# A change to a kernel

A Trainium2 kernel in raw Bass. Each change is traced through the code before it is run; then its result is given, and at the end why.

## The inputs

From the reference program:

~~~python
D_MODEL = 1024
BATCH = 1
SEQ = 256
DEPTH = 2
HGRN_HEADS = 8
HGRN_EXPAND = 128
HGRN_VDIM = 128
HGRN_KEY_WIDTH = HGRN_HEADS * HGRN_EXPAND
HGRN_VAL_WIDTH = HGRN_HEADS * HGRN_VDIM
HGRN_SCALE = HGRN_EXPAND ** -0.5
CHUNK = 64
F_MIN = 1e-6
CONV_CH = D_MODEL
CONV_K = 3
D_FF = 2816
N_EXPERTS = 8
TOP_K = 2
EPS = 1e-6
N_DENSE = (DEPTH + 1) // 2
N_MOE = DEPTH // 2
IN_SPLITS = (HGRN_KEY_WIDTH, HGRN_KEY_WIDTH, HGRN_VAL_WIDTH, HGRN_VAL_WIDTH,
             CONV_CH, CONV_CH, CONV_CH, D_MODEL, D_MODEL)
IN_WIDTH = sum(IN_SPLITS)
N_BRANCH = 4
BRANCH_W = 256
GM_GROUPS = 4
GM_CHUNK = 128
GM_GD = BRANCH_W // GM_GROUPS
POOL_WINDOWS = (2, 4, 8, 16)
POOL_GD = BRANCH_W // len(POOL_WINDOWS)
ATT_HEADS = 4
ATT_HD = BRANCH_W // ATT_HEADS
IDX_HEADS = 4
IDX_HD = 32
TOPK_MAX = 256
Q_BLOCK = 128
REL_BUCKETS = 32
REL_MAX_DIST = 128
CONV_K_2 = 31
IN_COLS = 2 * BRANCH_W + 4 * BRANCH_W + IDX_HEADS * IDX_HD + IDX_HD + IDX_HEADS + 2 * BRANCH_W + N_BRANCH * D_MODEL
def setup_inputs(seed=0):
    out = dict(first_inputs(seed))
    for name, value in second_inputs(seed + 1).items():
        if name != "x":
            out[name + "_2"] = value
    return out
def setup_inputs(seed=0):
    import zlib
    import numpy as np
    out = dict(_drawn_inputs(seed))
    spreads = {}
    factors = {'lower_bounds': 2.685, 'gm_v_g_2': 3.052, 'conv_ln_b_2': 4.691, 'conv_b_2': 3.182}
    for name, (base, spread) in spreads.items():
        noise = np.random.default_rng([zlib.crc32(name.encode()), seed]).standard_normal(out[name].shape)
        drawn = base * np.exp(spread * noise) if base else spread * noise
        out[name] = __import__('jax').numpy.asarray(drawn.astype(out[name].dtype))
    for name, factor in factors.items():
        out[name] = (out[name] * factor).astype(out[name].dtype)
    return out
~~~

## The kernel

This version passes the check below. Parts that the changes do not touch are left out, as marked.

~~~python
from contextlib import ExitStack, contextmanager
import numpy as np
import concourse.bass as bass
from concourse import mybir
F32 = mybir.dt.float32
F32R = mybir.dt.float32r
U8 = mybir.dt.uint8
I32 = mybir.dt.int32
ALU = mybir.AluOpType
ACT = mybir.ActivationFunctionType
AX = mybir.AxisListType.X
P = 128
S = 256
NT = S // P
D = 1024
KT = D // P
# ... lines 17 to 23 left out
CW = 512
# ... lines 25 to 30 left out
HALF = SLAB // 2
# ... lines 32 to 49 left out
class Tiles:
# ... lines 51 to 53 left out
        self.made, self.count, self.events, self.known = {}, {}, {}, known
# ... lines 55 to 59 left out
    def up(self, name, event=None, n=1):
        s = self.prefix + name
        self.count[s] = self.count.get(s, 0) + n
        if event:
            self.events[event] = (s, self.count[s])
        return self.sem(s), n
    def at(self, event):
        s, v = self.known.get(event, (None, 1)) if self.known is not None else ("first_pass", 1)
        assert s, event
        return self.sem(s), v
    def now(self, name):
        s = self.prefix + name
        return self.sem(s), self.count[s]
# ... lines 73 to 89 left out
    def memory(self):
# ... lines 91 to 93 left out
        self.XH = self.sb("XH", [P, KT, S], F32R)
        self.XL = self.sb("XL", [P, KT, S], F32R)
# ... lines 96 to 115 left out
        self.Z, self.GH, self.GL, self.SG, self.GN, self.GH_, self.GL_ = (z[n] for n in ("Z", "GH", "GL", "SG", "GN", "GH_", "GL_"))
        self.SG_, self.GN_, self.XEH, self.XEL, self.PM, self.PT, self.YH = (z[n] for n in ("SG_", "GN_", "XEH", "XEL", "PM", "PT", "YH"))
        self.LT, self.CVH, self.CVL = z["LT"], z["CVH"], z["CVL"]
        self.YL, self.GB, self.mo, self.Z2, self.HP, self.CA, self.CB, self.QT = (z[n] for n in ("YL", "GB", "mo", "Z2", "HP", "CA", "CB", "QT"))
        self.KTT, self.QI, self.LG, self.SCO, self.WRK, self.m8 = (z[n] for n in ("KTT", "QI", "LG", "SCO", "WRK", "m8"))
        self.X = self.sb("X", [P, NT, D])
        self.XN = self.sb("XN", [P, NT, D])
# ... lines 123 to 147 left out
        self.ident = self.sb("ident", [P, P])
# ... lines 149 to 152 left out
        self.ps = self.stack.enter_context(self.nc.psum_tensor("ps", [P, 8, CW], F32))
# ... lines 154 to 162 left out
    def seg(self, s):
        return self.Z[:, s * SEG:(s + 1) * SEG].rearrange("p (g t c) -> p g t c", g=2, t=NT)
    def conv_out(self):
        return self.Z[:, SCU * SEG:(SCU + 1) * SEG].rearrange("p (n c) -> p n c", c=S)
    def conv_in(self, n):
        at = (SQ if n % 2 == 0 else SF) * SEG
        return self.Z[:, at:at + 2 * CW].rearrange("p (i c) -> p i c", i=2)
    def head(self, s, h):
        at = s * SEG + (h // 4) * (NT * CW) + (h % 4) * P
        return self.Z[:, at:at + CW + P].rearrange("p (a c) -> p a c", c=P)[:, 0:5:4, :]
    def decays(self, b):
        return self.XN[:].rearrange("p t (l c) -> p t l c", l=8) if b == 0 else self.E1[:]
# ... lines 175 to 177 left out
    def skewed(self, h, t):
        at = S - P * t
        return self.skew[h, at:at + P * (2 * S - 1)].rearrange("(p l) -> p l", p=P)[:, 0:S]
class Engine:
    def __init__(self, eng, k):
# ... lines 183 to 188 stand in the diff
        return (self.n + self.shift) % RAW
    @contextmanager
    def again(self):
        kept = self.n
        self.n, self.shift, self.limit = 0, MOE_BASE, NE * FF_SLABS + LEAD
# ... lines 194 to 196 left out
def first_groups(l):
    return [(SF, 0), (SF, 1), (SQ, 0), (SQ, 1), (SV, 0), (SV, 1)]
def first_event(l, s, g):
    return f"m{l}.{'fvq'[s]}{g}"
UP, OVER = (2, 3, 6, 7), (4, 5, 6, 7)
# ... lines 202 to 207 stand in the diff
def probs(k):
    return k.XN[:].rearrange("p t d -> p (t d)").rearrange("p (s h q) -> p s h q", s=2, h=4)
def flat(v):
    return v.rearrange("p a b -> p (a b)")
class Sync(Engine):
    def slabs(self, upto, base=0):
        sp, k = self.eng, self.k
        while self.n < upto:
# ... lines 216 to 218 left out
            for h in range(2):
                part = slice(h * HALF, (h + 1) * HALF)
                sp.dma_start(k.raw[:, slot, part], k.a["W"][base + self.n, :, part]).then_inc(k.of(f"land{slot}{h}"), 16)
            self.n += 1
    def program(self):
        sp, k = self.eng, self.k
        for t in range(NT):
            for h in range(2):
                part = slice(h * CW, (h + 1) * CW)
                sp.dma_start(k.X[:, t, part], k.a["x"][t * P:(t + 1) * P, part]).then_inc(*k.up(f"d_x{t}{h}", f"x{t}{h}", 16))
# ... lines 229 to 239 left out
        for t in range(NT):
            sp.wait_ge(*k.at(f"g21p.out{t}1"))
            sp.dma_start(k.out[t * P:(t + 1) * P, :], k.X[:, t, :]).then_inc(*k.up("d_out", "stored", 16))
        sp.wait_ge(*k.at("stored"))
class Scalar(Engine):
    def hi(self, count=1):
        act, k = self.eng, self.k
        for _ in range(count):
            if self.n == self.limit:
                return
            slot, at = self.slot(), self.place_of()
            if self.n >= RING:
                act.wait_ge(k.of("pe_slab"), self.n - RING + 1)
            for h in range(2):
                part = slice(h * HALF, (h + 1) * HALF)
                act.wait_ge(k.of(f"land{at}{h}"), 16 * (self.n // RAW + 1))
                act.activation(k.whi[:, slot, part], k.raw[:, at, part], ACT.Copy).then_inc(*k.up("act_hi"))
            self.n += 1
    def turned(self, tag, gain, n=KT, at=0, bank0=0, into=None):
        act, k = self.eng, self.k
        for b in range(n // 2):
            bank, j = k.ps[:, bank0 + b, :], at + 2 * b
            act.wait_ge(*k.at(f"{tag}.tp{b}"))
            if gain is None:
                act.activation((into or k.XH)[:, j:j + 2, :], bank.rearrange("p (a b) -> p a b", a=2), ACT.Copy).then_inc(*k.up("act_split", f"{tag}{b}.h"))
                continue
            act.activation(k.XH[:, j, :], bank[:, 0:S], ACT.Copy, scale=gain(2 * b))
            act.activation(k.XH[:, j + 1, :], bank[:, S:], ACT.Copy, scale=gain(2 * b + 1)).then_inc(*k.up("act_split", f"{tag}{b}.h"))
    def split_tile(self, tag, t, gain):
        act, k = self.eng, self.k
# ... lines 270 to 277 stand in the diff
        self.eng.activation(k.rooted, k.eps, ACT.Sqrt)
    def norm_in(self, tag, gain):
        act, k = self.eng, self.k
        self.split_tile(tag, 0, gain)
        if self.finish:
            self.finish(1)
            self.finish = None
        self.hi()
        self.early = 0 if tag == "m0.n" else 1
        self.split_tile(tag, 1, gain)
        for t in range(NT):
            act.activation(k.XN[:, t, :], k.X[:, t, :], ACT.Square, accum_out=k.ss[:, t:t + 1]).then_inc(*k.up("act_step"))
        act.wait_ge(*k.now("act_step"))
        act.activation(k.rsin, k.ss, ACT.Sqrt, scale=1.0 / D, bias=k.eps).then_inc(*k.up("act_step", f"{tag}.rms"))
    def hi_pair(self):
        self.hi(2 - self.early)
        self.early = 0
    def first_group(self, l, n):
        act, k = self.eng, self.k
        T, (s, g) = f"m{l}.", first_groups(l)[n]
# ... lines 298 to 301 left out
        if s == SF:
# ... lines 303 to 306 left out
            if g == 0:
                act.wait_ge(*k.now("act_step"))
# ... lines 309 to 315 left out
    def late_group(self, T, it, j):
        act, k = self.eng, self.k
        n = 3 * it + j
        bank = 2 * (n % 2)
# ... lines 320 to 322 left out
        act.activation(to[:, 1], src[:, 1], ACT.Copy, scale=k.rsin[:, 1:2]).then_inc(*k.up("act_evac", f"{T}ev{j}.{it}"))
    def head_inputs(self, T, it):
        act, k = self.eng, self.k
        for b in range(2):
# ... lines 327 to 332 left out
            act.activation(k.LFH[:, b], k.head(SF, 2 * it + b), ACT.Copy).then_inc(*k.up("act_split", f"{T}lfh{b}.{it}"))
# ... lines 334 to 336 left out
            act.activation(stage[:, 0, 2:4, :], k.head(SQ, 2 * it + b), ACT.Copy, scale=HGRN_SCALE).then_inc(*k.up("act_split", f"{T}qs{b}.{it}"))
    def head_turned(self, T, it):
        act, k = self.eng, self.k
        for b in range(2):
            act.wait_ge(*k.at(f"{T}tq{b}.{it}"))
            act.activation(k.KQ[:, b], k.ps[:, 4 + b, :], ACT.Copy).then_inc(*k.up("act_evac", f"{T}kq{b}.{it}"))
# ... lines 343 to 349 left out
    def head_cross(self, T, it):
        act, k = self.eng, self.k
        for b in range(2):
# ... lines 353 to 355 left out
            act.activation(k.SC[:, b], k.ps[:, 4 + b, 0:P], ACT.Copy).then_inc(*k.up("act_split", f"{T}sx{b}.{it}"))
    def head_out(self, T, it):
        act, k = self.eng, self.k
        for b in range(2):
            h = 2 * it + b
            act.wait_ge(*k.at(f"{T}av{b}.{it}"))
            act.activation(k.head(SV, h), k.ps[:, 6 + b, 0:2 * P].rearrange("p (t c) -> p t c", t=NT), ACT.Copy).then_inc(*k.up("act_step"))
            for t in range(NT):
                col = 8 * (h // 4) + 4 * t + h % 4
                act.wait_ge(*k.now("act_step"))
                act.activation(k.SC[:, b], k.ps[:, 6 + b, t * P:(t + 1) * P], ACT.Square, accum_out=k.oss[:, col:col + 1]).then_inc(*k.up("act_step", f"{T}o{b}.{it}"))
    def conv_turned(self, T, n, bank):
# ... lines 368 to 371 left out
        act.activation(k.conv_in(n), k.ps[:, bank:bank + 2, :], ACT.Copy).then_inc(*k.up("act_evac", f"{T}c{n}.in"))
    def conv_split(self, T, g):
        act, k = self.eng, self.k
        act.wait_ge(*k.at(f"{T}c{2 * g + 1}.y"))
        act.activation(k.CVH[:, 4 * g:4 * g + 4, :], k.conv_out()[:, 4 * g:4 * g + 4, :], ACT.Copy).then_inc(*k.up("act_split", f"{T}cv{g}.h"))
    def mixer1(self, l):
        act, k = self.eng, self.k
        T = f"m{l}."
# ... lines 380 to 382 left out
        for n in range(6):
            self.hi_pair()
            self.first_group(l, n)
            if n == 0:
                act.wait_ge(*k.at(T + "lbs"))
                act.wait_ge(*k.at(T + "n.rms"))
                act.activation(flat(k.XN[:]), flat(k.ps[:, 4:8, :]), ACT.Copy).then_inc(*k.up("act_split", T + "lbd"))
# ... lines 390 to 436 left out
    def gate(self, T, g, tiles, norm):
# ... lines 438 to 453 left out
    def up(self, T, tiles, norm=None, after_first=None):
        for g in range(FF_GROUPS):
            self.hi_pair()
            if g:
                self.turn(T, g - 1, tiles)
            self.gate(T, g, tiles, norm)
            if g < NT and after_first:
                after_first(g)
    def down(self, T, tiles, between=None):
# ... lines 463 to 493 left out
    def distances(self, g):
# ... lines 495 to 498 left out
        act.activation(k.RB[:].rearrange("p t h l -> p (t h l)").rearrange("p (h l) -> p h l", h=4), k.ps[:, 4:8, :], ACT.Copy).then_inc(*k.up("act_step", "distc"))
    def experts(self, T):
# ... lines 501 to 503 left out
        for e in range(NE):
# ... lines 505 to 508 left out
            act.activation(k.YH[:], flat(k.ps[:, 4:6, :]), ACT.Copy, scale=k.gslot).then_inc(*k.up("act_split", f"{U}.yh"))
    def moe(self):
# ... lines 511 to 527 left out
        for t in range(NT):
            act.wait_ge(*k.at("x.end_dve" if t else "x.end_dve0"))
            act.activation(k.XN[:, t, :], k.X[:, t, :], ACT.Square, accum_out=k.ss[:, t:t + 1]).then_inc(*k.up("act_step"))
            act.wait_ge(*k.now("act_step"))
            act.activation(k.rs[:, t:t + 1], k.ss[:, t:t + 1], ACT.Sqrt, scale=1.0 / D, bias=k.eps).then_inc(*k.up("act_step", f"fin.rms{t}"))
    def post(self, T, t, ready, src, junk):
# ... lines 534 to 536 left out
        act.wait_ge(*k.at(f"{ready}{t}"))
        act.activation(junk, src(t), ACT.Square, accum_out=k.ss[:, t:t + 1]).then_inc(*k.up("act_step", f"{T}.ss{t}"))
        act.wait_ge(*k.now("act_step"))
        act.activation(k.rs[:, t:t + 1], k.ss[:, t:t + 1], ACT.Sqrt, scale=1.0 / D, bias=k.eps).then_inc(*k.up("act_step", f"{T}.rms{t}"))
# ... lines 541 to 547 left out
    def wide_group(self, T, n):
        act, k = self.eng, self.k
        g, src = ORDER2[n], k.ps[:, 2 * (n % 2):2 * (n % 2) + NT, :]
        Z = k.Z2[:].rearrange("p (n t c) -> p n t c", t=NT, c=CW)
# ... lines 552 to 570 left out
    def mixer2(self, l):
        act, k = self.eng, self.k
        T = f"x{l}m."
        ps, pc, sm, rs = k.ps, k.pc2, k.small, k.rsin
        HP, CA, CB, QT, KTT, QI = k.HP, k.CA, k.CB, k.QT, k.KTT, k.QI
        Z = k.Z2[:].rearrange("p (n t c) -> p n t c", t=NT, c=CW)
# ... lines 577 to 586 left out
        self.early = 0
# ... lines 588 to 600 left out
        act.activation(QI[:], ps[:, 4, :].rearrange("p (c t) -> p c t", c=2), ACT.Copy).then_inc(*k.up("act_evac", T + "qi"))
# ... lines 602 to 609 left out
        act.activation(HP[:, :, 30:], ps[:, 4, :].rearrange("p (c t) -> p c t", c=2), ACT.Copy).then_inc(*k.up("act_evac", T + "hp"))
# ... lines 611 to 614 left out
        act.activation(KTT[:], ps[:, 7, :].rearrange("p (c t) -> p c t", c=2), ACT.Copy).then_inc(*k.up("act_evac", T + "tc"))
# ... lines 616 to 619 left out
        for t in range(NT):
            act.activation(CB[:, 1, :], V[:, t, :], ACT.Square, accum_out=ss[:, t:t + 1]).then_inc(*k.up("act_step"))
            act.wait_ge(*k.now("act_step"))
# ... lines 623 to 632 left out
        act.activation(CB[:], ps[:, 5, :].rearrange("p (c t) -> p c t", c=2), ACT.Copy).then_inc(*k.up("act_evac", T + "gout"))
# ... lines 634 to 638 left out
        act.activation(DT, ps[0:64, 5, :].rearrange("p (a b) -> p a b", a=2), ACT.Copy).then_inc(*k.up("act_evac", T + "dt0"))
# ... lines 640 to 642 left out
        act.activation(DT, ps[0:64, 5, :].rearrange("p (a b) -> p a b", a=2), ACT.Copy).then_inc(*k.up("act_evac", T + "dt1"))
# ... lines 644 to 646 left out
        for c in range(2):
            act.activation(HP[:, c, 0:S], ps[:, 7, c * S:(c + 1) * S], ACT.Copy, scale=pc[:, 96 + c:97 + c]).then_inc(*k.up("act_evac", T + "plout"))
# ... lines 649 to 651 left out
        act.wait_ge(*k.at(T + "o"))
        act.activation(QT[:], ps[:, 6, :].rearrange("p (c t) -> p c t", c=2), ACT.Copy).then_inc(*k.up("act_evac", T + "aout"))
        for n, (done, src) in enumerate(((T + "conv", CA[:]), (T + "gout", CB[:]), (T + "plout", HP[:, :, 0:S]), (T + "aout", QT[:]))):
            act.wait_ge(*k.at(done))
            if n == 0:
# ... lines 657 to 664 stand in the diff
    def program(self):
        act, k = self.eng, self.k
        act.wait_ge(*k.at("ones1"))
        self.root_table()
        self.hi()
# ... lines 670 to 680 left out
class Vector(Engine):
    def lo(self, count=1):
        dve, k = self.eng, self.k
        for _ in range(count):
            if self.n == self.limit:
                return
            slot, at = self.slot(), self.place_of()
            for h in range(2):
                part = slice(h * HALF, (h + 1) * HALF)
                dve.wait_ge(k.of("act_hi"), 2 * self.n + h + 1)
                dve.tensor_tensor(k.wlo[:, at, part], k.raw[:, at, part], k.whi[:, slot, part], ALU.subtract).then_inc(*k.up("dve_lo"))
            self.n += 1
    def step(self, ins, event=None):
        ins.then_inc(*self.k.up("dve_step", event))
        self.eng.wait_ge(*self.k.now("dve_step"))
    def turned(self, tag, gain, n=KT, at=0, bank0=0, into=None):
        dve, k = self.eng, self.k
        XH, XL = into or (k.XH, k.XL)
        for b in range(n // 2):
            bank, j = k.ps[:, bank0 + b, :], at + 2 * b
            dve.wait_ge(*k.at(f"{tag}{b}.h"))
            if gain is None:
                dve.tensor_tensor(XL[:, j:j + 2, :], bank.rearrange("p (a b) -> p a b", a=2), XH[:, j:j + 2, :], ALU.subtract).then_inc(*k.up("dve_split", f"{tag}{b}.l"))
                continue
            dve.scalar_tensor_tensor(out=k.XL[:, j, :], in0=bank[:, 0:S], scalar=gain(2 * b), in1=k.XH[:, j, :], op0=ALU.mult, op1=ALU.subtract)
            dve.scalar_tensor_tensor(out=k.XL[:, j + 1, :], in0=bank[:, S:], scalar=gain(2 * b + 1), in1=k.XH[:, j + 1, :], op0=ALU.mult,
                                     op1=ALU.subtract).then_inc(*k.up("dve_split", f"{tag}{b}.l"))
    def rest_tile(self, tag, t, gain):
        dve, k = self.eng, self.k
# ... lines 710 to 718 stand in the diff
            self.finish(0)
        self.rest_tile(tag, 0, gain)
        added = tag in ("f0n", "m1.n", "e.n")
        if added:
            self.finish(1)
# ... lines 724 to 728 left out
        self.rest_tile(tag, 1, gain)
    def norm_in(self, tag, gain):
        dve, k = self.eng, self.k
        self.rest_tiles(tag, gain)
        dve.wait_ge(*k.at(f"{tag}.rms"))
        dve.reciprocal(k.rsin, k.rsin).then_inc(*k.up("dve_step", f"{tag}.rs"))
    def add(self, T, t, ready, src):
        dve, k = self.eng, self.k
        dve.wait_ge(*k.at(f"{ready}{t}"))
        for h in range(2):
            x = k.X[:, t, h * CW:(h + 1) * CW]
            dve.tensor_tensor(x, src(t)[:, h, :], x, ALU.add).then_inc(*k.up("dve_x", f"{T}{t}{h}"))
    def lower_bounds(self, T, l):
# ... lines 742 to 746 left out
        dve.tensor_tensor(e, a, both, ALU.subtract).then_inc(*k.up("dve_step", T + "lbe"))
        dve.wait_ge(*k.at(T + "lbx"))
        self.step(dve.tensor_tensor(s, e[:, 0], e[:, 1], ALU.add))
# ... lines 750 to 757 left out
        if l == 0:
            dve.wait_ge(*k.at("ident"))
        for n in range(2 * KT):
            d = dve.tensor_scalar(diag[:, n, :], k.ident[:], k.small[:, 104 + n:105 + n], None, ALU.mult)
        d.then_inc(*k.up("dve_step", T + "diag"))
    def forget(self, T, l, g):
# ... lines 764 to 772 left out
        dve.tensor_scalar(f, f, F_MIN, None, ALU.max).then_inc(*k.up("dve_step", T + "kn"))
    def head_rest(self, T, it):
        dve, k = self.eng, self.k
        for b in range(2):
            dve.wait_ge(*k.at(f"{T}lfh{b}.{it}"))
            dve.tensor_tensor(k.LFL[:, b], k.head(SF, 2 * it + b), k.LFH[:, b], ALU.subtract).then_inc(*k.up("dve_split", f"{T}lfl{b}.{it}"))
# ... lines 779 to 814 left out
    def conv3(self, T, l, n):
# ... lines 816 to 820 left out
        pair = [(2 * n + i, k.conv_in(n)[:, i, :]) for i in range(2)]
# ... lines 822 to 829 left out
    def conv_rest(self, T, g):
        dve, k = self.eng, self.k
        at = slice(4 * g, 4 * g + 4)
        dve.wait_ge(*k.at(f"{T}cv{g}.h"))
        dve.tensor_tensor(k.CVL[:, at, :], k.conv_out()[:, at, :], k.CVH[:, at, :], ALU.subtract).then_inc(*k.up("dve_split", f"{T}cv{2 * g + 1}.l"))
    def mixer1(self, l):
        dve, k = self.eng, self.k
        T = f"m{l}."
        c0, ps, pc = l * LCOLS, k.ps, k.pcols
# ... lines 839 to 844 left out
        if l == 0:
# ... lines 846 to 848 left out
            dve.tensor_copy(k.masks[:], k.mask_load[:]).then_inc(*k.up("dve_step", "masks"))
# ... lines 850 to 885 left out
        dve.tensor_tensor(YB[:, 0], ps[:, 0:2, :], k.seg(SGB)[:, 0], ALU.mult).then_inc(*k.up("dve_step", T + "b.ev0"))
# ... lines 887 to 891 left out
        dve.tensor_tensor(YB[:, 1], ps[:, 2:4, :], k.seg(SGB)[:, 1], ALU.mult).then_inc(*k.up("dve_step", T + "b.ev1"))
# ... lines 893 to 906 left out
    def gate(self, T, g, tiles, norm):
# ... lines 908 to 922 left out
    def up(self, T, tiles, norm=None, after_first=None):
        for g in range(FF_GROUPS):
            self.lo(2)
            if g:
                self.turn(T, g - 1, tiles)
            self.gate(T, g, tiles, norm)
            if g < NT and after_first:
                after_first(g)
    def down(self, T, tiles, between=None):
# ... lines 932 to 969 left out
    def experts(self, T, POS):
# ... lines 971 to 975 left out
        for e in range(NE):
# ... lines 977 to 980 left out
            dve.scalar_tensor_tensor(out=k.YL[:], in0=flat(k.ps[:, 4:6, :]), scalar=k.gslot, in1=k.YH[:], op0=ALU.mult, op1=ALU.subtract).then_inc(*k.up("dve_split", f"{U}.yl"))
# ... lines 982 to 985 left out
    def first_max(self, src, m, onehot):
        dve, k = self.eng, self.k
        A, TM, RI = k.hot(1), k.mo[:, 292:294], k.small[:, 144:152]
# ... lines 989 to 995 left out
    def router_tables(self):
# ... lines 997 to 999 left out
        dve.tensor_scalar(k.small[:, 144:152], k.iota[:, 0:NE], -1.0, float(NE), ALU.mult, ALU.add).then_inc(*k.up("dve_step"))
        dve.wait_ge(*k.at("e.rw"))
        self.step(dve.tensor_copy(k.RWS[:, :, 0:NE], k.RW[:]))
        dve.tensor_tensor(k.RWS[:, :, NE:], k.RW[:], k.RWS[:, :, 0:NE], ALU.subtract).then_inc(*k.up("dve_step", "e.rws"))
    def bias_rows(self):
# ... lines 1005 to 1008 left out
        dve.tensor_copy(rbb, rbt.rearrange("p (h o) -> p h o", o=1).broadcast_to([REL_BUCKETS, 4, P])).then_inc(*k.up("dve_step", "rbb"))
    def moe(self):
        dve, k = self.eng, self.k
        ps, mo, rs = k.ps, k.mo, k.rsin
# ... lines 1013 to 1022 left out
        dve.tensor_copy(k.LT[0:2 * NE, :], ps[0:2 * NE, 6, 0:S]).then_inc(*k.up("dve_step", "e.ltc"))
# ... lines 1024 to 1034 left out
        self.step(dve.scalar_tensor_tensor(out=B, in0=OH1, scalar=-BIG, in1=LG, op0=ALU.mult, op1=ALU.add))
# ... lines 1036 to 1041 left out
        x.then_inc(*k.up("dve_step", "e.xn"))
# ... lines 1043 to 1067 left out
        for t in range(NT):
# ... lines 1069 to 1072 left out
            for h in range(2):
                part = slice(h * CW, (h + 1) * CW)
                dve.scalar_tensor_tensor(out=k.X[:, t, part], in0=k.X[:, t, part], scalar=k.rs[:, t:t + 1], in1=k.GB[:, part], op0=ALU.mult,
                                         op1=ALU.mult).then_inc(*k.up("dve_x", f"fin.out{t}{h}"))
    def post(self, T, t, src, scale):
# ... lines 1078 to 1082 left out
        dve.tensor_tensor(k.XN[:, t, :], src(t), k.GP[:], ALU.mult).then_inc(*k.up("dve_step"))
# ... lines 1084 to 1087 left out
        for h in range(2):
            x = k.X[:, t, h * CW:(h + 1) * CW]
            dve.scalar_tensor_tensor(out=x, in0=k.XN[:, t, h * CW:(h + 1) * CW], scalar=rs, in1=x, op0=ALU.mult, op1=ALU.add).then_inc(*k.up("dve_x", f"{T}.out{t}{h}"))
# ... lines 1091 to 1096 left out
    def attend_logits(self, T, t, l):
# ... lines 1098 to 1104 left out
        for r in range(2):
            dve.scalar_tensor_tensor(out=LG[:, r:4:2, :], in0=k.ps[:, 6 + r, :].rearrange("p (b c) -> p b c", b=2), scalar=0.125, in1=k.RB[:, t, r:4:2, :], op0=ALU.mult,
                                     op1=ALU.add).then_inc(*k.up("dve_step", f"{T}lg{t}"))
        dve.wait_ge(*k.at(T + "n1"))
        dve.wait_ge(*k.now("dve_step"))
        self.step(dve.tensor_tensor(LG[:], LG[:], NM.rearrange("p (o c) -> p o c", o=1).broadcast_to([P, 4, S]), ALU.add))
        self.step(dve.tensor_reduce(mx, LG[:], AX, ALU.max))
        dve.tensor_tensor(LG[:], LG[:], over_heads(mx), ALU.subtract).then_inc(*k.up("dve_step", f"{T}lm{t}"))
    def attend_probs(self, T, t):
# ... lines 1114 to 1116 left out
        self.step(dve.tensor_reduce(sums, LG[:], AX, ALU.add))
        self.step(dve.reciprocal(sums, sums))
        dve.tensor_tensor(LG[:], LG[:], over_heads(sums), ALU.mult).then_inc(*k.up("dve_step", f"{T}p{t}"))
    def topk(self, T, r):
# ... lines 1121 to 1129 left out
        if r == TOPK // 8 - 1:
            dve.tensor_scalar(SCO[:], W[:], -3.2e38, -BIG, ALU.is_gt, ALU.mult).then_inc(*k.up("dve_step", T + "n0"))
    def conv(self, T, taps):
# ... lines 1133 to 1135 left out
        for j in taps:
            if j == 0:
                dve.wait_ge(*k.at(T + "hp"))
                for c in range(2):
                    x = dve.tensor_scalar(CA[:, c, :], HP[:, c, 0:S], dw(c, 0), pc[:, 86 + c:87 + c], ALU.mult, ALU.add)
            else:
# ... lines 1142 to 1147 stand in the diff
        ps, pc, sm = k.ps, k.pc2, k.small
        HP, CA, CB, SCO = k.HP, k.CA, k.CB, k.SCO
        Z = k.Z2[:].rearrange("p (n t c) -> p n t c", t=NT, c=CW)
        U, V, A, GT = Z[:, 0, :, 0:BW], Z[:, 0, :, BW:], Z[:, 3, :, 0:BW], Z[:, 3, :, BW:]
        WI = sm[:, 80:88].rearrange("p (t h) -> p t h", t=NT)
        REL = flat(k.XN[:]).rearrange("p (h t s) -> p h t s", h=4, t=NT)
# ... lines 1154 to 1164 left out
        for h in range(4):
            for t in range(NT):
                if h == 0:
                    x = dve.tensor_scalar(SCO[:, t, :], REL[:, h, t], WI[:, t, h:h + 1], None, ALU.mult)
                else:
                    x = dve.scalar_tensor_tensor(out=SCO[:, t, :], in0=REL[:, h, t], scalar=WI[:, t, h:h + 1], in1=SCO[:, t, :], op0=ALU.mult, op1=ALU.add)
            self.step(x, T + "s0" if h == 3 else None)
        self.lo()
        dve.memset(HP[:, :, 0:30], 0.0).then_inc(*k.up("dve_step"))
        dve.wait_ge(*k.now("dve_step"))
# ... lines 1175 to 1184 left out
        for c in range(2):
            x = dve.scalar_tensor_tensor(out=CA[:, c, :], in0=ps[:, 5, 0:S], scalar=-1.0 / BW, in1=CA[:, c, :], op0=ALU.mult, op1=ALU.add)
        self.step(x)
        dve.tensor_tensor(CB[:], CA[:], CA[:], ALU.mult).then_inc(*k.up("dve_step", T + "sq"))
# ... lines 1189 to 1191 left out
        for c in range(2):
            dve.tensor_tensor(CA[:, c, :], CA[:, c, :], CB[:, 0, :], ALU.mult).then_inc(*k.up("dve_step", T + "ln"))
# ... lines 1194 to 1204 left out
        for t in range(NT):
            x = dve.tensor_tensor(V[:, t, :].rearrange("p (g d) -> p g d", g=4), ps[:, 5, t * BW:(t + 1) * BW].rearrange("p (g d) -> p g d", g=4), wb, ALU.add)
# ... lines 1207 to 1212 left out
        self.lo()
        self.lo()
        self.attend_probs(T, 1)
        self.lo()
        self.lo()
# ... lines 1218 to 1238 stand in the diff
    def program(self):
        dve, k = self.eng, self.k
        dve.memset(k.eps, EPS).then_inc(*k.up("dve_step"))
        dve.memset(k.ones1[:], 1.0).then_inc(*k.up("dve_step", "ones1"))
        self.lo()
# ... lines 1244 to 1258 left out
class Tensor(Engine):
    def slab(self, terms, event=None):
        pe, k = self.eng, self.k
        slot, at = self.slot(), self.place_of()
        pe.wait_ge(k.of("dve_lo"), 2 * self.n + 2)
        for term in terms:
            mm = self.term(slot, at, *term)
        mm.then_inc(*k.up("pe_slab", event))
        self.n += 1
    def term(self, slot, at, ps, xh, xl, cols, first, last):
        pe, k = self.eng, self.k
# ... lines 1270 to 1276 stand in the diff
        slots.append(self.slot())
        ats.append(self.place_of())
        self.n += 1
        for t in range(NT):
            for s, terms in enumerate((first, second)):
                half = len(terms) // 2
                if between:
                    between(8 * t + 4 * s)
                if t == 0:
                    pe.wait_ge(k.of("dve_lo"), 2 * (self.n - 2 + s) + 2)
                for i, term in enumerate(terms[t * half:(t + 1) * half]):
                    if between and i:
                        between(8 * t + 4 * s + 4 * i / half)
# ... lines 1290 to 1296 stand in the diff
    def columns(self, half, bank, XH, XL, tiles=NT, step=1):
        return [(self.k.ps[:, bank + step * t, :], XH[:, 4 * half + c, t * P:(t + 1) * P], XL[:, 4 * half + c, t * P:(t + 1) * P],
                 slice(c * CW, (c + 1) * CW), half == 0 and c == 0, half == 1 and c == 3)
                for t in range(tiles) for c in range(4)]
    def rows(self, j, n, GH, GL, banks):
        return [(self.k.ps[:, banks[t][h], :], GH[:, 2 * j + c, t * P:(t + 1) * P], GL[:, 2 * j + c, t * P:(t + 1) * P],
                 slice(c * D + h * CW, c * D + (h + 1) * CW), j == 0 and c == 0, j == n - 1 and c == 1)
                for t in range(len(banks)) for c in range(2) for h in range(2)]
    def turned(self, tag, ready, src, n=KT, bank0=0, ready2=()):
        pe, k = self.eng, self.k
        for e in ready:
            pe.wait_ge(*k.at(e))
        for b in range(n // 2):
            if b == n // 4:
                for e in ready2:
                    pe.wait_ge(*k.at(e))
            bank = k.ps[:, bank0 + b, :]
            for i in range(2):
                for t in range(NT):
                    mm = pe.transpose(bank[:, i * S + t * P:i * S + (t + 1) * P], src(2 * b + i, t), k.ident[:])
            mm.then_inc(*k.up("pe_turn", f"{tag}.tp{b}"))
# ... lines 1318 to 1330 stand in the diff
    def leave(self, tag, first, second, events):
        self.pair(first, second, events, None, lambda s: self.norm_tile(tag, 0) if s == 14 and tag else None)
    def project(self, event, bank, step=1, split=None, XH=None, XL=None, between=None):
        pe, k = self.eng, self.k
        for half in range(2):
            if split:
                pe.wait_ge(*k.at(f"{split}{2 * half + 1}.l"))
            self.slab(self.columns(half, bank, XH or k.XH, XL or k.XL, step=step), event if half else None)
            if between and half == 0:
                between()
    def lower_bounds(self, T):
# ... lines 1342 to 1347 left out
        mm.then_inc(*k.up("pe_prod", T + "lbs"))
    def late_half(self, T, it, j, half):
# ... lines 1350 to 1358 left out
        self.slab(self.columns(half, 2 * (n % 2), k.XH, k.XL), f"{T}u{j}.mm.{it}" if half else None)
    def conv_turn(self, T, n, it, j):
        pe, k = self.eng, self.k
        g, bank = n // 2, 2 * ((3 * it + j) % 2)
# ... lines 1363 to 1384 left out
    def head_sums(self, T, it, b):
# ... lines 1386 to 1399 left out
        mm.then_inc(*k.up("pe_prod", f"{T}cum{b}.{it}"))
    def head_scores(self, T, it, b):
# ... lines 1402 to 1412 left out
        mm.then_inc(*k.up("pe_prod", f"{T}sc{b}.{it}"))
    def head_out(self, T, it):
        pe, k = self.eng, self.k
        pe.wait_ge(*k.at(f"{T}sm1.{it}"))
        for b in range(2):
            E = k.decays(b)
            pe.matmul(k.ps[:, 4 + b, 0:P], E[:, 0, 7, :], E[:, 1, 7, :], start=True, stop=True).then_inc(*k.up("pe_prod", f"{T}sc2{b}.{it}"))
# ... lines 1420 to 1423 left out
        for b in range(2):
            o, vv = k.ps[:, 6 + b, :], k.head(SV, 2 * it + b)
            pe.wait_ge(*k.at(f"{T}sx{b}.{it}"))
            pe.matmul(o[:, P:2 * P], k.SC[:, b], vv[:, 0, :], start=False, stop=True).then_inc(*k.up("pe_prod", f"{T}av{b}.{it}"))
    def mixer1(self, l):
        pe, k = self.eng, self.k
        T = f"m{l}."
        if l == 0:
            pe.wait_ge(*k.at("pcols"))
            pe.wait_ge(*k.at("ident"))
# ... lines 1434 to 1478 left out
    def turn(self, T, g, tiles):
        pe, k = self.eng, self.k
        r = g % 3
        GN, turned = (k.GN[:, r], k.ps[:, 6:8, 0:S]) if tiles == NT else (k.GN_[:, r:r + 1], k.ps[:, 3, 0:S].rearrange("p (a b) -> p a b", a=2))
# ... lines 1483 to 1489 left out
    def up(self, T, tiles, norm=None, after_first=None):
        pe, k = self.eng, self.k
        XH, XL = (k.XH, k.XL) if tiles == NT else (k.XEH, k.XEL)
        for g in range(FF_GROUPS):
            if g >= 3:
                pe.wait_ge(*k.at(f"{T}.gn{g - 3}"))
            if norm and g == 0:
                self.enter(norm, self.columns(0, 0, XH, XL), self.columns(1, 0, XH, XL), (None, f"{T}.mm0"))
            for half in range(2 if g or not norm else 0):
                self.slab(self.columns(half, tiles * (g % 3), XH, XL, tiles), f"{T}.mm{g}" if half else None)
            if g:
                self.turn(T, g - 1, tiles)
            if g < NT and after_first:
                after_first(g)
    def down(self, T, tiles, between=None, then=None):
        pe, k = self.eng, self.k
        GH, GL, banks = (k.GH, k.GL, ((0, 1), (4, 5))) if tiles == NT else (k.GH_, k.GL_, ((4, 5),))
# ... lines 1507 to 1582 left out
    def moe(self):
        pe, k = self.eng, self.k
        ps, mo = k.ps, k.mo
# ... lines 1586 to 1593 left out
        mm.then_inc(*k.up("pe_prod", "e.lt"))
# ... lines 1595 to 1606 left out
        pe.matmul(o[:, 2 * NE:3 * NE], k.ltri[:, 1, :], SEL[:, 1, :], start=False, stop=True).then_inc(*k.up("pe_prod", "e.cum"))
# ... lines 1608 to 1618 left out
        self.down(T, NT, then=then)
    def attend_logits(self, T, t):
# ... lines 1621 to 1625 left out
        mm.then_inc(*k.up("pe_prod", f"{T}qk{t}"))
# ... lines 1627 to 1636 left out
    def channel_sum(self, event, src):
# ... lines 1638 to 1640 left out
        mm.then_inc(*k.up("pe_prod", event))
    def pool_windows(self, T, half):
# ... lines 1643 to 1648 left out
        mm.then_inc(*k.up("pe_prod", f"{T}d{half}"))
    def pool_project(self, T, half):
# ... lines 1651 to 1653 left out
        mm.then_inc(*k.up("pe_prod", f"{T}pj{half}"))
    def mixer2(self, l):
        pe, k = self.eng, self.k
        T = f"x{l}m."
        ps = k.ps
        Z = k.Z2[:].rearrange("p (n t c) -> p n t c", t=NT, c=CW)
        U, V = Z[:, 0, :, 0:BW], Z[:, 0, :, BW:]
        Q, K, VA, A = Z[:, 1, :, BW:], Z[:, 2, :, 0:BW], Z[:, 2, :, BW:], Z[:, 3, :, 0:BW]
# ... lines 1662 to 1683 left out
        mm.then_inc(*k.up("pe_prod", T + "ip"))
# ... lines 1685 to 1716 left out
        mm.then_inc(*k.up("pe_prod", T + "mix"))
# ... lines 1718 to 1720 left out
        for c in range(2):
            for t in range(NT):
                mm = pe.transpose(ps[:, 5, c * S + t * P:c * S + (t + 1) * P], U[:, t, c * P:(c + 1) * P], k.ident[:])
# ... lines 1724 to 1741 left out
        self.attend_turn(T, 1)
        main()
        pe.wait_ge(*k.at(T + "pt1"))
        for h in range(4):
            o = ps[64 * (h % 2):64 * (h % 2) + 64, 6, (h // 2) * S:(h // 2 + 1) * S]
# ... lines 1747 to 1765 stand in the diff
        self.ffn1()
        self.mixer1(1)
        self.moe()
        self.eng.wait_ge(*self.k.at("rb"))
        self.norm_tile("g10n", 0)
# ... lines 1771 to 1776 left out
class Pool(Engine):
    def start(self):
        pool, k = self.eng, self.k
        pool.dma_start(k.pcols[:], k.a["pcols"]).then_inc(*k.up("d_pcols", "pcols", 16))
        pool.memset(k.ident[:], 0.0).then_inc(*k.up("pool_step", "ident0"))
        pool.wait_ge(*k.at("ident0"))
        pool.affine_select(out=k.ident[:], in_=k.ident[:], compare_op=ALU.not_equal, fill=1.0, base=0, pattern=[[-1, P]],
                           channel_multiplier=1).then_inc(*k.up("pool_step", "ident"))
# ... lines 1785 to 1788 left out
        pool.iota(k.iota_[:].bitcast(I32), pattern=[[1, P]], base=0, channel_multiplier=0).then_inc(*k.up("pool_step", "e.iota_"))
        pool.memset(k.ltri[:, 1:3, :], 1.0).then_inc(*k.up("pool_step", "e.ltri1"))
        pool.wait_ge(*k.at("e.ltri1"))
        pool.affine_select(out=k.ltri[:, 0, :], in_=k.ltri[:, 1, :], compare_op=ALU.is_gt, fill=0.0, base=0, pattern=[[1, P]],
                           channel_multiplier=-1).then_inc(*k.up("pool_step", "e.ltri"))
    def loads2(self):
# ... lines 1795 to 1799 left out
        pool.memset(k.ones[:], 1.0).then_inc(*k.up("pool_step", "ones"))
        pool.dma_start(k.pc2[:], k.a["pc2"][0]).then_inc(*k.up("d_pc2", "pc2", 16))
    def moe(self):
        pool, k = self.eng, self.k
        pool.wait_ge(*k.at("m1.out11"))
        pool.dma_start(k.GB[:], k.a["norm_ffn"][1:2, :].broadcast_to([P, D])).then_inc(*k.up("d_gb", "e.gb", 16))
# ... lines 1806 to 1814 left out
        pool.dma_start(k.GB[:], k.a["final_norm"].rearrange("(o d) -> o d", o=1).broadcast_to([P, D])).then_inc(*k.up("d_fin", "fin.g", 16))
    def post_gain(self, T, ready, name, l):
        pool, k = self.eng, self.k
        for e in ready:
            pool.wait_ge(*k.at(e))
        pool.dma_start(k.GP[:], k.a[name][l:l + 1, :].broadcast_to([P, D])).then_inc(*k.up("d_gp", T + "g", 16))
    def causal(self, event, done, base):
        pool, k = self.eng, self.k
        pool.wait_ge(*k.at(event))
        for t in range(NT):
            pool.affine_select(out=k.SCO[:, t, :], in_=k.SCO[:, t, :], compare_op=ALU.is_ge, fill=-BIG, base=t * P, pattern=[[-1, S]],
                               channel_multiplier=1).then_inc(*k.up("pool_step", done))
    def layer2(self, l):
        pool, k = self.eng, self.k
        T = f"x{l}m."
        pool.dma_start(k.WS[:], k.a["gm_wsT"][l]).then_inc(*k.up("d_ws", f"ws{l}", 16))
        pool.dma_start(k.PW[0:64], k.a["pool_w_2"][l].rearrange("g c d -> c g d")).then_inc(*k.up("d_pw", f"pw{l}", 16))
        pool.dma_start(k.gvb[:], k.a["gm_v_g_2"][l:l + 1, :].broadcast_to([P, BW])).then_inc(*k.up("d_gvb", f"gvb{l}", 16))
        pool.wait_ge(*k.at(f"ws{l}"))
        pool.affine_select(out=k.WS[:], in_=k.WS[:], compare_op=ALU.is_ge, fill=0.0, base=0, pattern=[[0, 4], [1, P]],
                           channel_multiplier=-1).then_inc(*k.up("pool_step", f"wsm{l}"))
        self.post_gain(f"g1{l}p", ["fin.out11", "rb"] if l == 0 else ["g20p.out11"], "ffn1_post_g_2", l)
# ... lines 1837 to 1842 stand in the diff
            pool.dma_start(k.pc2[:], k.a["pc2"][1]).then_inc(*k.up("d_pc2", "pc2n", 16))
            pool.wait_ge(*k.at("g20p.out11"))
    def program(self):
        self.start()
        self.loads2()
# ... lines 1848 to 1876 left out
def level_tables():
    s, t = np.arange(P)[:, None], np.arange(P)[None, :]
    mats, masks = [], []
    for m in LEVELS:
        same = s // (2 * m) == t // (2 * m)
        first = (t // m) % 2 == 0
# ... lines 1883 to 1965 left out
~~~

## The check

Each version is built for the chip and then run in the instruction-level simulator with its race detector on. The run must end, and the outputs must be finite and agree with the reference within bounds. A version can fail by a data race, a semaphore race, a deadlock, NaN or inf, wrong values, a read of memory that it has not written, or a refusal by the build. The simulator fills memory that was never written with NaN and refuses most reads of bytes that still belong to an earlier tile.

## Change 1, to the kernel above

~~~diff
--- before.py
+++ after.py
@@ -183,6 +183,10 @@
         self.eng, self.k = eng, k
         self.n, self.shift, self.limit = 0, 0, N_SLABS
         self.early, self.owed, self.finish = 0, 0, None
+    def branch_rows(self, k):
+        Z = k.Z2[:].rearrange("p (n t c) -> p n t c", t=NT, c=CW)
+        return [k.XN[:].rearrange("p t (h c) -> p t h c", h=2)] + [
+            Z[:, n:n + 2].rearrange("p n t c -> p (n t c)").rearrange("p (t h c) -> p t h c", t=NT, h=2) for n in (0, 2)]
     def slot(self):
         return (self.n + self.shift) % RING
     def place_of(self):
@@ -202,6 +206,7 @@
 ENTRY = {"m0.n": ("x", UP, UP, 4), "f0n": ("m0.out", OVER, OVER, 4), "m1.n": ("f0.out", UP, UP, 4), "e.n": ("m1.out", OVER, (4, 5, 0, 2), 0),
          "g10n": ("fin.out", (0, 1, 2, 3), UP, 8), "x0m.n": ("g10p.out", UP, (3, 6, 7, 4), 8), "g20n": ("x0m.p.out", (0, 1, 2, 3), (2, 3, 4, 5), 8),
          "g11n": ("g20p.out", UP, UP, 8), "x1m.n": ("g11p.out", UP, (3, 6, 7, 4), 8), "g21n": ("x1m.p.out", (0, 1, 2, 3), (2, 3, 4, 5), 8)}
+ENTRY.update({f"x{l}m.y": (f"x{l}m.Ym", (4, 5, 0, 1), (2, 3, 0, 1), 8) for l in range(2)})
 ORDER2 = [3, 0, 1, 2] + list(range(4, 12))
 def over_heads(v):
     return v.rearrange("p (h o) -> p h o", o=1).broadcast_to([P, 4, S])
@@ -270,8 +275,10 @@
         banks = ENTRY[tag][1 + t]
         for p in range(KT // 2):
             act.wait_ge(*k.at(f"{tag}.tp{t}{p}"))
-            for c in (2 * p, 2 * p + 1):
+            for c in (2 * p, 2 * p + 1) if gain else ():
                 x = act.activation(k.XH[:, c, t * P:(t + 1) * P], k.ps[:, banks[p], c % 2 * P:(c % 2 + 1) * P], ACT.Copy, scale=gain(c))
+            if gain is None:
+                x = act.activation(k.XH[:, 2 * p:2 * p + 2, t * P:(t + 1) * P], k.ps[:, banks[p], 0:2 * P].rearrange("p (a b) -> p a b", a=2), ACT.Copy)
             x.then_inc(*k.up("act_split", f"{tag}.h{t}{p}"))
     def root_table(self):
         k = self.k
@@ -657,8 +664,10 @@
                 act.wait_ge(*k.at(T + "w11.mm"))
             act.activation(k.XH[:, 2 * n:2 * n + 2, :], src, ACT.Copy).then_inc(*k.up("act_split", f"{T}xh{n}"))
         self.hi(4)
-        self.turned(T + "y", None)
-        self.hi(3)
+        self.split_tile(T + "y", 0, None)
+        self.hi()
+        self.split_tile(T + "y", 1, None)
+        self.hi(2)
         self.finish = lambda t: self.post(T + "p", t, T + "mm1.", lambda t: flat(ps[:, 4 + 2 * t:6 + 2 * t, :]), k.Z2[:, 0:D])
         self.finish(0)
         self.hi()
@@ -710,9 +719,13 @@
         banks = ENTRY[tag][1 + t]
         for p in range(KT // 2):
             dve.wait_ge(*k.at(f"{tag}.h{t}{p}"))
-            for c in (2 * p, 2 * p + 1):
+            for c in (2 * p, 2 * p + 1) if gain else ():
                 x = dve.scalar_tensor_tensor(out=k.XL[:, c, t * P:(t + 1) * P], in0=k.ps[:, banks[p], c % 2 * P:(c % 2 + 1) * P], scalar=gain(c),
                                              in1=k.XH[:, c, t * P:(t + 1) * P], op0=ALU.mult, op1=ALU.subtract)
+            if gain is None:
+                part = slice(t * P, (t + 1) * P)
+                x = dve.tensor_tensor(k.XL[:, 2 * p:2 * p + 2, part], k.ps[:, banks[p], 0:2 * P].rearrange("p (a b) -> p a b", a=2),
+                                      k.XH[:, 2 * p:2 * p + 2, part], ALU.subtract)
             x.then_inc(*k.up("dve_split", f"{tag}.l{t}{p}"))
     def rest_tiles(self, tag, gain):
         if self.finish:
@@ -1142,6 +1155,18 @@
                 for c in range(2):
                     x = dve.scalar_tensor_tensor(out=CA[:, c, :], in0=HP[:, c, j:j + S], scalar=dw(c, j), in1=CA[:, c, :], op0=ALU.mult, op1=ALU.add)
             self.step(x, T + "cv" if j == 30 else None)
+    def gated(self, T, n, t, ready, into, event):
+        dve, k = self.eng, self.k
+        bank, gate = 4 * (n % 2) + 2 * t, 4 + 2 * (3, 0, 1, 2)[n]
+        Z = k.Z2[:].rearrange("p (n t c) -> p n t c", t=NT, c=CW)
+        dve.wait_ge(*k.at(ready))
+        dve.tensor_tensor(into[:, t], k.ps[:, bank:bank + 2, :], Z[:, gate:gate + 2, t, :], ALU.mult).then_inc(*k.up("dve_step", event))
+    def merged(self, T, t, Y, TM):
+        dve, k = self.eng, self.k
+        dve.wait_ge(*k.at(f"{T}y3{t}"))
+        dve.wait_ge(*k.at(f"{T}Y2{t}"))
+        for h in range(2):
+            dve.tensor_tensor(Y[:, t, h], Y[:, t, h], TM[:, t, h], ALU.add).then_inc(*k.up("dve_step", f"{T}Ym{t}{h}"))
     def mixer2(self, l):
         dve, k = self.eng, self.k
         T = f"x{l}m."
@@ -1218,21 +1243,26 @@
         for n, src in enumerate((CA[:], CB[:], HP[:, :, 0:S], k.QT[:])):
             dve.wait_ge(*k.at(f"{T}xh{n}"))
             dve.tensor_tensor(k.XL[:, 2 * n:2 * n + 2, :], src, k.XH[:, 2 * n:2 * n + 2, :], ALU.subtract).then_inc(*k.up("dve_split", f"{T}xl{n}"))
-        Y = k.XN[:].rearrange("p t (h c) -> p t h c", h=2)
-        TM = Z[:, 0:2].rearrange("p n t c -> p (n t c)").rearrange("p (t h c) -> p t h c", t=NT, h=2)
+        Y, TM, TN = self.branch_rows(k)
         dve.wait_ge(*k.at(T + "z11"))
-        for n, branch in enumerate((3, 0, 1, 2)):
-            banks = (0, 2) if n % 2 == 0 else (4, 6)
-            self.lo()
-            dve.wait_ge(*k.at(f"{T}br{n}"))
-            for t in range(NT):
-                x = dve.tensor_tensor(Y[:, t] if n == 0 else TM[:, t], ps[:, banks[t]:banks[t] + 2, :], Z[:, 4 + 2 * branch:6 + 2 * branch, t, :], ALU.mult)
-            self.step(x, f"{T}y{n}")
-            if n:
-                for h in range(2):
-                    x = dve.tensor_tensor(Y[:, :, h], Y[:, :, h], TM[:, :, h], ALU.add).then_inc(*k.up("dve_step", f"{T}Y{h}" if n == 3 else None))
-                dve.wait_ge(*k.now("dve_step"))
-        self.turned(T + "y", None)
+        self.lo()
+        self.gated(T, 0, 0, f"{T}br0", Y, None)
+        self.gated(T, 0, 1, f"{T}br0", Y, f"{T}y0")
+        self.lo()
+        self.gated(T, 1, 0, f"{T}br1", TM, f"{T}y10")
+        self.gated(T, 1, 1, f"{T}br1", TM, f"{T}y1")
+        self.lo()
+        self.gated(T, 2, 0, f"{T}br20", TN, f"{T}y20")
+        dve.wait_ge(*k.at(f"{T}Y10"))
+        self.gated(T, 3, 0, f"{T}br30", TM, f"{T}y30")
+        self.merged(T, 0, Y, TM)
+        self.gated(T, 2, 1, f"{T}br21", TN, f"{T}y21")
+        self.rest_tile(T + "y", 0, None)
+        self.lo()
+        dve.wait_ge(*k.at(f"{T}Y11"))
+        self.gated(T, 3, 1, f"{T}br31", TM, f"{T}y31")
+        self.merged(T, 1, Y, TM)
+        self.rest_tile(T + "y", 1, None)
         self.lo(3)
         self.owed = 1
         self.finish = lambda t: self.post(T + "p", t, lambda t: flat(ps[:, 4 + 2 * t:6 + 2 * t, :]), 1.0)
@@ -1270,7 +1300,7 @@
         pe.matmul(ps, xh, k.whi[:, slot, cols], start=first, stop=False)
         pe.matmul(ps, xh, k.wlo[:, at, cols], start=False, stop=False)
         return pe.matmul(ps, xl, k.whi[:, slot, cols], start=False, stop=last)
-    def pair(self, first, second, events, split=None, between=None):
+    def pair(self, first, second, events, split=None, between=None, early=None):
         pe, k = self.eng, self.k
         slots, ats = [self.slot()], [self.place_of()]
         self.n += 1
@@ -1290,7 +1320,9 @@
                     if split and i % 2 == 0:
                         pe.wait_ge(*k.at(f"{split}.l{t}{i // 2 if half == KT else 2 * s + i // 2}"))
                     mm = self.term(slots[s], ats[s], *term)
-                if t == 0 and s == 1 and events[0]:
+                if t == 0 and s == 0 and early:
+                    mm.then_inc(*k.up("pe_prod", early))
+                elif t == 0 and s == 1 and events[0]:
                     mm.then_inc(*k.up("pe_prod", events[0]))
                 elif t == 1:
                     mm.then_inc(*k.up("pe_slab", events[1 + s]))
@@ -1318,13 +1350,14 @@
     def norm_tile(self, tag, t):
         pe, k = self.eng, self.k
         ready, banks = ENTRY[tag][0], ENTRY[tag][1 + t]
+        X = k.XN if tag.endswith("y") else k.X
         for p in range(KT // 2):
             if p % 2 == 0:
                 pe.wait_ge(*k.at(f"{ready}{t}{p // 2}"))
             if t and p == 0:
                 pe.wait_ge(*k.at(f"{tag}.l03"))
             for c in (2 * p, 2 * p + 1):
-                mm = pe.transpose(k.ps[:, banks[p], c % 2 * P:(c % 2 + 1) * P], k.X[:, t, c * P:(c + 1) * P], k.ident[:])
+                mm = pe.transpose(k.ps[:, banks[p], c % 2 * P:(c % 2 + 1) * P], X[:, t, c * P:(c + 1) * P], k.ident[:])
             mm.then_inc(*k.up("pe_turn", f"{tag}.tp{t}{p}"))
     def enter(self, tag, first, second, events):
         self.pair(first, second, (None,) + events, tag, lambda s: self.norm_tile(tag, 1) if s == ENTRY[tag][3] else None)
@@ -1747,19 +1780,27 @@
             pe.matmul(o, VA[:, 0, h * 64:(h + 1) * 64], probs(k)[:, 0, h, :], start=True, stop=False, skip_group_check=True)
             mm = pe.matmul(o[:, P:], VA[:, 1, h * 64:(h + 1) * 64], probs(k)[:, 1, h, P:], start=False, stop=True, skip_group_check=True)
         mm.then_inc(*k.up("pe_prod", T + "o"))
-        for n in range(4):
+        def branch(n):
             banks = ((0, 1), (2, 3)) if n % 2 == 0 else ((4, 5), (6, 7))
-            pe.wait_ge(*k.at(f"{T}xl{n}"))
-            if n == 0:
-                pe.wait_ge(*k.at(T + "z11"))
-            if n == 1:
-                pe.wait_ge(*k.at(T + "aout"))
-            if n >= 2:
-                pe.wait_ge(*k.at(f"{T}y{n - 2}"))
-            self.slab([(ps[:, banks[t][h], :], k.XH[:, 2 * n + c, t * P:(t + 1) * P], k.XL[:, 2 * n + c, t * P:(t + 1) * P],
-                        slice(c * D + h * CW, c * D + (h + 1) * CW), c == 0, c == 1) for t in range(NT) for c in range(2) for h in range(2)], f"{T}br{n}")
-        self.turned(T + "y", [T + "Y0"], lambda i, t: k.XN[:, t, i * P:(i + 1) * P], ready2=[T + "Y1"])
-        self.project(f"{T}mm0", 4, step=2, split=T + "y")
+            return [(ps[:, banks[t][h], :], k.XH[:, 2 * n + c, t * P:(t + 1) * P], k.XL[:, 2 * n + c, t * P:(t + 1) * P],
+                     slice(c * D + h * CW, c * D + (h + 1) * CW), c == 0, c == 1) for t in range(NT) for c in range(2) for h in range(2)]
+        def inside(s):
+            if s == 0:
+                pe.wait_ge(*k.at(T + "xl2"))
+                pe.wait_ge(*k.at(T + "y0"))
+            elif s == 4:
+                pe.wait_ge(*k.at(T + "xl3"))
+                pe.wait_ge(*k.at(T + "y1"))
+            elif s == 14:
+                self.norm_tile(T + "y", 0)
+        pe.wait_ge(*k.at(T + "xl0"))
+        pe.wait_ge(*k.at(T + "z11"))
+        self.slab(branch(0), T + "br0")
+        pe.wait_ge(*k.at(T + "xl1"))
+        pe.wait_ge(*k.at(T + "aout"))
+        self.slab(branch(1), T + "br1")
+        self.pair(branch(2), branch(3), (T + "br30", T + "br21", T + "br31"), between=inside, early=T + "br20")
+        self.enter(T + "y", self.columns(0, 4, k.XH, k.XL, step=2), self.columns(1, 4, k.XH, k.XL, step=2), (None, T + "mm0"))
         self.leave(f"g2{l}n", self.columns(0, 5, k.XH, k.XL, step=2), self.columns(1, 5, k.XH, k.XL, step=2), (T + "mm1.0", None, T + "mm1.1"))
     def program(self):
         self.mixer1(0)
@@ -1837,6 +1878,11 @@
         self.post_gain(T + "p", [f"g1{l}p.out11"], "mix_post_g_2", l)
         self.causal(T + "s0", T + "s1", 0)
         self.causal(T + "n0", T + "n1", 0)
+        Y, TM, TN = self.branch_rows(k)
+        for n, rows in ((1, TM), (2, TN)):
+            for t in range(NT):
+                pool.wait_ge(*k.at(f"{T}y{n}{t}" if n == 2 or t == 0 else f"{T}y1"))
+                pool.tensor_tensor(Y[:, t], Y[:, t], rows[:, t], ALU.add).then_inc(*k.up("pool_step", f"{T}Y{n}{t}"))
         self.post_gain(f"g2{l}p", [T + "p.out11"], "ffn2_post_g_2", l)
         if l == 0:
             pool.wait_ge(*k.at("g20n.l13"))
~~~

### Trace

1. Hunks in order:
   - `branch_rows` gives Y over XN, TM over Z2 slots 0-1, and TN over Z2 slots 2-3.
   - `ENTRY` gains `x{l}m.y`: ready `Ym`, banks (4,5,0,1) and (2,3,0,1), step 8.
   - `split_tile` and `rest_tile` take `gain=None`.
   - The ACT tail becomes split 0, `hi()`, split 1, `hi(2)`.
   - DVE gains `gated` and `merged`; its branch loop is unrolled.
   - `pair` gains `early`. `norm_tile` reads XN for tags ending in y.
   - PE runs branches 2 and 3 as a pair, then `enter`.
   - Pool gains four adds into Y, with events Y10, Y11, Y20 and Y21.

2. Indices. `gated` uses `bank = 4*(n%2)+2*t`: n=0 takes 0 and 2, n=1 takes 4 and 6, n=2 takes 0 and 2, n=3 takes 4 and 6. This matches `branch(n)`. The gate slots are 10, 4, 6, 8, the old `4 + 2*branch`. Operands are [P,2,512] on each side. Each DVE multiply has one PSUM input. The Pool add touches SBUF only, which the Trainium skill's PSUM page permits for GpSimd.

3. `pair(branch(2), branch(3), ...)`: each list has 8 terms, so half = 4. Step values are 0..3 (tile 0, branch 2), 4..7 (tile 0, branch 3), 8..11 and 12..15. Increments are `br20` by `early`, `br30` by `events[0]`, then `br21` and `br31` on pe_slab. At step 0 the wait on `y0` frees banks 0-3; at step 4 `y1` frees banks 4-7. At 14, `norm_tile` waits for Ym00 and Ym01, which need y30 and Y20. Neither needs anything PE issues after step 7, so there is no cycle.

4. PSUM of the transposes. Tile 0 uses 4,5,0,1: 4,5 were read by y30 and 0,1 by y20, both before Ym00. PE is then filling 6,7, other banks. Tile 1 uses 2,3,0,1 at step 8 of `enter`: y21 and Ym1 close 2,3, while `{tag}.l03` closes 0,1. Projection bank 4 is first written after the wait on `l00`, bank 6 after Ym1, and bank 5 in `leave`. These places are ordered.

5. XH and XL. `split_tile(T+"y",0)` writes columns 0:P, while PE may still read columns P:2P for branch 3. The tile 0 readers precede tp00 on PE, whose matmuls complete in order. Tile 1 is rewritten only after tp10, behind every branch matmul. In `enter`, `half == KT` is 4 == 8, false, so the split waits are l00,l01,l02,l03 and then l10..l13, which matches the columns.

6. Slab supply: could `enter` starve? Number the slabs from branch 0 and let L be the DVE lead. Three `lo` calls precede br20, so branch 3 needs L of at least 1. The old code made 7 calls before waiting on `mm1.0`, which needs slab 7, so L is at least 1. `enter` needs slab 5 before its step 8, yet only 4 + L slabs are ready before `rest_tile(...,1)`. That requires L = 2; with L = 1 it is a deadlock.

7. Which L? `g20n` also has entry 8, so slabs 8 and 9 must be ready before its second `rest_tile`. Its calls are 7 + L, one owed, and whatever lines 724-728 add. `up` makes two calls per two-slab group, including group 0, so a steady lead suggests nothing beyond the owed call; that makes L = 2. Those lines are left out, so this leans to no deadlock but does not prove it. ACT has 4+1 plus its lead before split 1, at least 6. The `hi` and `lo` counts ahead of `finish` are unchanged at 7.

8. TM overwrite. `gated(T,3,0,...,TM)` follows `dve.wait_ge(*k.at(f"{T}Y10"))`, and tile 1 follows `Y11`. Pool has read the old rows by then. TN has its own region; VA in slot 2 is last read by the `o` matmuls, ahead of br20 on PE. `merged` waits for its own y3t and for Y2t. DVE is fenced.

9. Pool, by hand. Program: wait y10; Y[:,0] += TM[:,0] (Y10); wait y1; Y[:,1] += TM[:,1] (Y11); wait y20; Y[:,0] += TN[:,0] (Y20); wait y21; Y[:,1] += TN[:,1] (Y21). Does Y20 have an order after the write of Y10? Its waits are y10, y1 and y20. The DVE increments y20 before executing its wait on Y10. PE's br20 depends on y0 and y1, not on a Pool event. So no semaphore path runs from completion of Y10 to Y20, though both write and Y20 reads Y[:,0].

10. Does Y21 share that hole? y21 comes after DVE waited for Y20. That pool_step count also includes the increment of Y11. This pair is ordered by way of DVE; only tile 0 is open.

11. Does the engine order close step 9? The Trainium skill's GPSIMD page says completion gates whoever waits on the semaphore and does not hold back the next Pool instruction. Its measured hazard is between different cores, whereas here each core re-reads its own partitions, so silicon may be right. A checker that wants a semaphore between dependent instructions would still report it. The printed Pool code waits for `ident0` before `affine_select` on the same tile and for `e.ltri1` likewise, both same-partition dependencies. ACT even fences its repeated writes of SC. Those fences suggest that such ordering is required; the intervening Y11 carries no wait on Y10.

12. Remaining names: `Y0` and `Y1` lose their writer and their PE reader together. `y0`, `y10`, `y1`, `y20`, `y21`, `y30`, `y31` all have writers. The ACT junk write to Z2 slot 0 follows mm1.0, hence all TM tile 0 readers.

13. Weighing: data movement, banks and slab order look sound, with the unseen lead as a lesser deadlock risk. The strongest fault is the unfenced Pool read-modify-write of Y[:,0], Y10 followed by Y20. The forecast is a data race report there; the doubt is whether same-engine Pool order counts as an order for the detector.

Verdict before the run: it fails with a data race (chance of passing: 38 in 100).

### Result

The version failed with a data race.

~~~text
RaceCondition: Single-core race (core 0)
READ(XN) without proper synchronization with prior op WRITE(XN) which is Pool instruction #44, but this READ is only synchronized with Pool instructions through #43.
Prior Instruction I-2702 :  PL TensorTensor wait:S[dve_step]>=321 out=[dt.float32@XN_set:[[2048, 128], [1, 1024]]] in=[dt.float32@XN_set:[[2048, 128], [1, 1024]], dt.float32@Z2_set:[[12288, 128], [1, 1024]]] op=AluOpType.add  update:S[pool_step]++1
Current Instruction I-2706 :  PL TensorTensor wait:S[dve_step]>=323 out=[dt.float32@XN_set:[[2048, 128], [1, 1024]]] in=[dt.float32@XN_set:[[2048, 128], [1, 1024]], dt.float32@Z2_set+2048:[[12288, 128], [1, 1024]]] op=AluOpType.add  update:S[pool_step]++1
~~~

## Trying a fix

Step 9 found it. I-2702, waiting for dve_step 321, is Y10 writing XN tile 0; I-2706, waiting for 323, is Y20 reading it, synchronized only through Pool #43 while Y10 is #44. Pool must wait for Y1{t} before adding TN.

~~~diff
--- before.py
+++ after.py
@@ -1883,4 +1883,6 @@
             for t in range(NT):
                 pool.wait_ge(*k.at(f"{T}y{n}{t}" if n == 2 or t == 0 else f"{T}y1"))
+                if n == 2:
+                    pool.wait_ge(*k.at(f"{T}Y1{t}"))
                 pool.tensor_tensor(Y[:, t], Y[:, t], rows[:, t], ALU.add).then_inc(*k.up("pool_step", f"{T}Y{n}{t}"))
         self.post_gain(f"g2{l}p", [T + "p.out11"], "ffn2_post_g_2", l)
~~~

The wait puts Y20 behind the completed write of Y10, and the same line orders Y21 behind Y11. Both awaited adds are issued earlier on Pool and need only y10 and y1, so no cycle arises and no count changes. What remains is a fault the race hid, chiefly the slab lead of steps 6 and 7: a lead of one would deadlock in enter. A lead of two is likely, so passing is favoured. Chance of passing: 79 in 100.

The patched version passed the check.

The pass confirms that waiting on `Y10` orders the Pool adds on tile 0, and that no deadlock or further race followed; it was not run on a chip. This cures the fault and keeps the Pool adds. The wait on `Y11` adds nothing, since DVE already ordered that pair. The forecast's lead of two guessed at left-out lines.

## Why change 1 failed

Pool order on its own queue does not count as an order between dependent adds; the message sets that rule. Before the change DVE made these adds and fenced each round with `dve.wait_ge(*k.now("dve_step"))`. A chip would likely be unharmed: both adds start at the same partition, so each Q7 core re-reads its own rows, while the stale read on the Trainium skill's GPSIMD page needs another core's write.

The trace in hindsight. The forecast was right, and by the reported pair: step 9 found Y10 followed by Y20, and step 11 kept it open instead of trusting the queue.

Step 9 has one false clause, "PE's br20 depends on y0 and y1". `inside(0)` waits for y0, while y1 is waited for at `s == 4`, after the matmuls of steps 0 to 3 that carry br20. The finding is unaffected.

The result settles the doubt of step 13, whether same-engine Pool order counts: it does not. Steps 6 and 7 left a deadlock open on lines left out. The patched version keeps that slab order and ends, so the lead sufficed in the simulator.

To carry over. When a change adds Pool instructions that update one buffer in turn, look for a semaphore path from each one's completion to the next on the same bytes. Such a path may exist for one tile through another engine's wait (here Y21) and be missing for its neighbour (Y20).
